# A change to a kernel

A Trainium2 kernel in raw Bass. Each change is traced through the code before it is run; then its result is given, and at the end why.

## The inputs

From the reference program:

~~~python
D_MODEL = 1024
BATCH = 1
SEQ = 256
DEPTH = 1
N_META = 16
BLOCK = 128
PAD_FRONT = BLOCK - N_META
N_HEADS = 8
QK_NOPE = 64
QK_ROPE = 32
V_DIM = 64
Q_LORA = 256
KV_LORA = 128
ROPE_THETA = 10000.0
ATTN_SCALE = (QK_NOPE + QK_ROPE) ** -0.5
ATTN_WIDTH = N_HEADS * V_DIM
CONV_DIM = 512
CONV_GROUPS = 8
CONV_W = 3
MIX_WIDTH = ATTN_WIDTH + CONV_DIM
IN_COLS = Q_LORA + KV_LORA + QK_ROPE + 3 * CONV_DIM
SPLITS = [Q_LORA, Q_LORA + KV_LORA, Q_LORA + KV_LORA + QK_ROPE,
          Q_LORA + KV_LORA + QK_ROPE + CONV_DIM, Q_LORA + KV_LORA + QK_ROPE + 2 * CONV_DIM]
N_GROUPS = 4
EXPERTS_PER_GROUP = 8
N_EXPERTS = N_GROUPS * EXPERTS_PER_GROUP
TOP_K = 2
D_FF = 256
EPS = 1e-6
NEG_INF = -1e30
CHUNK = 64
Q_BLOCK = 128
DA_HEADS = 4
DA_HEAD_DIM = 64
DA_V_DIM = 2 * DA_HEAD_DIM
DA_WIDTH = DA_HEADS * DA_V_DIM
ALIBI_MAX = 8.0
RET_HEADS = 4
RET_QK_DIM = 64
RET_V_DIM = 128
RET_WIDTH = RET_HEADS * RET_V_DIM
MIX_WIDTH_2 = DA_WIDTH + RET_WIDTH
DA_V_COLS = DA_WIDTH
def setup_inputs(seed=0):
    out = dict(first_inputs(seed))
    for name, value in second_inputs(seed + 1).items():
        if name != "x":
            out[name + "_2"] = value
    return out
def setup_inputs(seed=0):
    import zlib
    import numpy as np
    out = dict(_drawn_inputs(seed))
    spreads = {}
    factors = {'b_group_router': 3.972,
     'attn_norm_g_2': 2.908,
     'da_lambda_q2_2': 7.501,
     'da_lambda_k2_2': 5.629,
     'da_subln_g_2': 7.81,
     'ffn_norm_g_2': 3.974,
     'router_group_b_2': 8.0,
     'router_expert_b_2': 8.0,
     'final_norm_g_2': 8.045,
     'da_lambda_q1_2': 8.0}
    for name, (base, spread) in spreads.items():
        noise = np.random.default_rng([zlib.crc32(name.encode()), seed]).standard_normal(out[name].shape)
        drawn = base * np.exp(spread * noise) if base else spread * noise
        out[name] = __import__('jax').numpy.asarray(drawn.astype(out[name].dtype))
    for name, factor in factors.items():
        out[name] = (out[name] * factor).astype(out[name].dtype)
    return out
~~~

## The kernel

This version passes the check below. Parts that the changes do not touch are left out, as marked.

~~~python
from contextlib import ExitStack
import numpy as np
import concourse.bass as bass
from concourse import mybir
ALU = mybir.AluOpType
ACT = mybir.ActivationFunctionType
F32 = mybir.dt.float32
I32 = mybir.dt.int32
F32R = mybir.dt.float32r
AX = mybir.AxisListType.X
P = 128
D = 1024
KC = D // P
TOK = 256
TT = TOK // P
META = 16
COLS = META + TOK
EPS = 1e-6
NEG = -1e30
HEADS, NOPE, ROPE, VD = 8, 64, 32, 64
QK = NOPE + ROPE
QL, KVL = 256, 128
# ... lines 23 to 26 left out
DH = 4
DD = 64
DV = 128
LAMBDA_INIT = 0.2
LN_GAMMA = [float(np.log1p(-np.exp2(-5.0 - h))) for h in range(DH)]
# ... lines 32 to 37 stand in the diff
CH = 2048
def stream_of_phase_one(t):
# ... lines 40 to 82 left out
def two_block_kernel(nc, t, out):
    ctx = ExitStack()
    with ctx:
        def sb(name, shape, dt=F32):
            return ctx.enter_context(nc.sbuf_tensor(name, shape, dt))
# ... lines 88 to 107 left out
        def ev(name):
            name = SHARED[name][0] if name in SHARED else name
            if name not in events:
                events[name] = ctx.enter_context(nc.semaphore(name))
            return events[name]
# ... lines 113 to 119 left out
        xT = sb("xT", [P, KC, COLS])
        gain_row = sb("gain_row", [P, D])
        ident = sb("ident", [P, P])
        ones = sb("ones", [P, P])
        before = sb("before", [P, P])
        gk = sb("gk", [P, 4, KC])
        gq = sb("gq", [P, 2])
        gkv = sb("gkv", [P, 1])
        rows = sb("rows", [21, P])
        cols = sb("cols", [P, 21])
# ... lines 130 to 135 stand in the diff
        rounds_i = sb("rounds_i", [P, 2], I32)
        small = sb("small", [P, 640])
        ps = ctx.enter_context(nc.psum_tensor("ps", [P, 8, 512], F32))
# ... lines 139 to 153 left out
        tiny = carve(small)
# ... lines 155 to 186 left out
        r_c = tiny(1)
        slot_weight = tiny(1)
        ahead = tiny(3)
# ... lines 190 to 192 left out
        r_gm = tiny(2, 4)
        r_pen = tiny(2, 4)
# ... lines 195 to 205 stand in the diff
        kr = a(3, ROPE, start=1152)
        cqT = a(2, TOK)
# ... lines 208 to 213 left out
        pr = a(2, 4, COLS)
# ... lines 215 to 222 left out
        rtmp = a(HEADS, ROPE)
        mask = a(COLS)
# ... lines 225 to 232 stand in the diff
        y = m(D)
        wonehot = m(TT, P)
        comb = m(TT, EXPERTS)
        posm = m(TT, EXPERTS)
        routed = m(TT, EXPERTS)
        mask1 = m(TT, EXPERTS)
# ... lines 239 to 266 stand in the diff
        on_da = qdT.rearrange("p h t -> p (h t)").rearrange("p (t n) -> p t n", t=TT)
        on_r = kdT.rearrange("p h t -> p (h t)").rearrange("p (t n) -> p t n", t=TT)
# ... lines 269 to 273 left out
        chunk_used = ev("chunk_used")
        phase_one = stream_of_phase_one(t)
        phase_two = stream_of_phase_two(t)
        moes = [
            dict(tag="m1", gate=t["w_gate"], up=t["w_up"], down=t["w_down"], ff=256, gains=1),
            dict(tag="m2", gate=t["expert_w_gate_2"], up=t["expert_w_up_2"], down=t["expert_w_down_2"], ff=512,
                 gains=3),
        ]
        TURN = {"m1": 1, "m2": 2}
        EARLIER = {"m1": 0, "m2": PAIRS}
        n = len(phase_one)
        for cfg, after in zip(moes, (phase_two, [])):
# ... lines 286 to 300 left out
        def extra_rounds(eng, tag):
# ... lines 302 to 304 left out
            first = eng.value_load(rounds_i[0:1, 0:1], min_val=0, max_val=MAX_ROUNDS - 1)
# ... lines 306 to 308 left out
        def _(sp):
            def load(n0, spec, turn, per_turn):
                src, shape = spec
# ... lines 312 to 320 left out
            for cfg, rest in zip(moes, (phase_two, [])):
# ... lines 322 to 335 left out
                extra, earlier_x = extra_rounds(sp, tag)
# ... lines 337 to 357 left out
        def _(pool):
            def keep_where(v, op, fill, base, pattern, mult):
                return pool.affine_select(out=v, in_=v, compare_op=op, fill=fill, base=base, pattern=pattern,
                                          channel_multiplier=mult)
            pool.memset(ident[:, :], 0.0).then_inc(ev("g0"), 1)
            pool.memset(ones[:, :], 1.0).then_inc(ev("tables_ready"), 1)
# ... lines 364 to 366 left out
            keep_where(ident[:, :], ALU.not_equal, 1.0, 0, [[-1, P]], 1).then_inc(ev("tables_ready"), 1)
            keep_where(before[:, :], ALU.is_ge, 0.0, -1, [[1, P]], -1).then_inc(ev("tables_ready"), 1)
# ... lines 369 to 374 stand in the diff
            for j, name in enumerate(("pre_ffn_norm", "attn_norm_g_2", "ffn_norm_g_2")):
                pool.dma_start(gk[:, j + 1, :], t[name][0].rearrange("(p c) -> p c", c=KC))\
# ... lines 377 to 386 left out
            for j, name in enumerate(("da_lambda_q1_2", "da_lambda_q2_2", "da_lambda_k1_2", "da_lambda_k2_2")):
                pool.dma_start(lams[:, j, :], t[name].broadcast_to([P, DD])).then_inc(ev("lams_in"), 16)
            def squares_sum(src, dst, waits, tag, done):
                n = 0 if tag == "conv" else 2 * CC - 2
                for c in range(CC):
# ... lines 392 to 396 left out
                    if c:
                        add = pool.tensor_tensor(dst, dst, sq[:, 2, :], ALU.add)
# ... lines 399 to 407 left out
            def split_tokens(tag):
                for tt in range(TT):
                    pool.wait_ge(ev("xs_ready"), {"m1": 4, "m2": 8}[tag] + tt)
                    pool.tensor_copy(xs_high[:, tt, :].bitcast(F32R), xs[:, tt, :]).then_inc(ev("xs_high"), 1)
                    pool.wait_ge(ev("xs_high"), 2 * TURN[tag] - 1 + tt)
                    pool.tensor_tensor(xs_low[:, tt, :].bitcast(F32R), xs[:, tt, :], xs_high[:, tt, :], ALU.subtract)\
                        .then_inc(ev("xs_low"), 1)
            pool.wait_ge(*nth("mixed1", TT))
            pool.iota(dist_i, pattern=[[-1, TOK]], base=P, channel_multiplier=1).then_inc(ev("dist_i_ready"), 1)
            split_tokens("m1")
            pool.wait_ge(ev("dist_ready"), 1)
            pool.iota(dist_i, pattern=[[1, TOK]], base=0, channel_multiplier=-1).then_inc(ev("lag_i_ready"), 1)
            pool.wait_ge(ev("decay_raw"), DH)
            keep_where(decay, ALU.is_ge, 0.0, 0, [[0, DH], [1, TOK]], -1).then_inc(ev("decay_ready"), 1)
            split_tokens("m2")
        def products_done(cfg, n, j, sfx=""):
            if sfx:
                return ev(f"{cfg['tag']}_x_used"), n * cfg["per"] + j
            return chunk_used, n * cfg["per"] + (cfg["base"] + j)
# ... lines 427 to 433 stand in the diff
                act.activation(hT[:, 0:ff // P, :], ps[:, 6, 0:ff].rearrange("p (c s) -> p c s", s=P), ACT.Copy)\
# ... lines 435 to 454 stand in the diff
        def moe_vector(dve, cfg, chain):
            tag, ff, per = cfg["tag"], cfg["ff"], cfg["per"]
            ups = KC * ff // CH * 4
            def expert_cols(v, pair):
                return v[:, :, bass.ds(2 * pair, 2)].unsqueeze(3).broadcast_to([P, TT, 2, CAP])
            def slots():
# ... lines 461 to 473 stand in the diff
                dve.tensor_tensor(four(wonehot), expert_cols(posm, pair), slots(), ALU.is_equal)\
                    .then_inc(ev(f"wraw{sfx}"), 1)
# ... lines 476 to 488 stand in the diff
                dve.tensor_tensor(hs[:, 0:ff], sil[:, 0:ff], ps[:, 5, 0:ff], ALU.mult).then_inc(ev(f"h{sfx}"), 1)
            def take_scatter(n, sfx=""):
                dve.wait_ge(ev(f"scatp{sfx}"), n + 1)
                dve.tensor_reduce(slot_weight, ps[:, 7, 0:256], AX, ALU.max).then_inc(ev(f"scat{sfx}"), 1)
                dve.tensor_scalar(scat.bitcast(F32R), ps[:, 7, 0:256].rearrange("p (t s) -> p t s", s=P), 0.0, None,
                                  ALU.is_gt)\
                    .then_inc(ev(f"scat{sfx}"), 1)
            def take_y(n, sfx=""):
                dve.wait_ge(ev(f"y0p{sfx}"), n + 1)
                dve.wait_ge(ev(f"scat{sfx}"), n * 2 + 2)
                dve.tensor_scalar(y[:, 0:512], ps[:, 6, :], slot_weight, None, ALU.mult).then_inc(ev(f"y0{sfx}"), 1)
                for half in range(2):
                    v, high, low = (u_[:, 512 * half:512 * half + 512] for u_ in (y, y_high, y_low))
                    dve.wait_ge(ev(f"y{half}{sfx}"), n + 1)
# ... lines 503 to 576 stand in the diff
                        j += 2
                return j
            def turn_hidden(n, sfx=""):
                pe.wait_ge(ev(f"h{sfx}"), n + 1)
                for c in range(fc):
                    tr = pe.transpose(ps[:, 6, c * P:(c + 1) * P], hs[:, c:ff:fc], ident[:, :])
                tr.then_inc(ev(f"hTp{sfx}"), 1)
            def turn_weights(n, sfx=""):
                pe.wait_ge(ev(f"wonehot{sfx}"), n + 1)
                for tt in range(TT):
                    tr = pe.transpose(ps[:, 7, tt * P:(tt + 1) * P], wonehot[:, tt, :], ident[:, :])
                tr.then_inc(ev(f"scatp{sfx}"), 1)
            def down(get, used, j, n, sfx=""):
                pe.wait_ge(ev(f"hT{sfx}"), n + 1)
                for c0 in range(0, fc, 2):
                    chunks = get(j, (2, D))
                    for half in range(2):
                        if half == 1 and c0 == 0:
                            pe.wait_ge(ev(f"scat{sfx}"), n * 2 + 2)
                        for k in range(2):
                            for e in range(2):
                                mm = pe.matmul(ps[CAP * e:CAP * e + CAP, 6 + half, :],
                                               hT[:, c0 + k, CAP * e:CAP * e + CAP],
                                               chunks[e][:, k, 512 * half:512 * half + 512],
                                               start=(c0 + k == 0), stop=(c0 + k == fc - 1), skip_group_check=True)
                                if half == 1 and k == 1:
                                    mm.then_inc(used, 1)
                        if half == 0 and c0 + 2 == fc:
                            mm.then_inc(ev(f"y0p{sfx}"), 1)
                    j += 2
            def scatter(n, half, first, last, sfx=""):
                pe.wait_ge(ev(f"y_parts{sfx}"), n * 4 + (2 * half + 2))
                for part, v in enumerate((y_high, y_low)):
                    for tt in range(TT):
                        mm = pe.matmul(ps[:, 2 * tt + half, :], scat[:, tt, :].bitcast(F32R),
# ... lines 612 to 618 stand in the diff
                        views = []
                        for e in range(2):
                            slot, lap = (n0 + j + e) % RING, (n0 + j + e) // RING
                            pe.wait_ge(landed[slot], turn * (16 * (2 * per // RING)) + 16 * (lap + 1))
# ... lines 623 to 657 stand in the diff
            pe.wait_ge(ev("rounds"), TURN[tag])
# ... lines 659 to 684 stand in the diff
            def over(v, n):
                return v.unsqueeze(2).broadcast_to([P, TT, n])
            def first_of(values, top, hit, ids, lowest, mask_out, n):
                chain(dve.tensor_tensor(hit, values, over(top, n), ALU.is_ge))
                chain(dve.scalar_tensor_tensor(hit, hit, -64.0, ids, ALU.mult, ALU.add))
                chain(dve.tensor_reduce(lowest, hit, AX, ALU.min))
# ... lines 691 to 696 stand in the diff
            dve.tensor_tensor(r_gd, A, over(r_gmax, GROUPS), ALU.subtract).then_inc(ev("router_diff"), 1)
# ... lines 698 to 707 left out
            chain(dve.scalar_tensor_tensor(em, mask1, -2e30, em, ALU.mult, ALU.add))
            chain(dve.tensor_reduce(r_m2, em, AX, ALU.max))
# ... lines 710 to 715 stand in the diff
            dve.wait_ge(ev("router_exp"), 2 * TURN[tag])
# ... lines 717 to 722 left out
            chain(dve.tensor_tensor(comb, comb, e_t, ALU.add))
# ... lines 724 to 734 stand in the diff
            chain(dve.tensor_reduce(rnd[:, 3:4], rnd[:, 0:3], AX, ALU.add))
            dve.tensor_copy(rounds_i[:, TURN[tag] - 1:TURN[tag]], rnd[:, 3:4]).then_inc(ev("rounds"), 1)
        def route_scalar(act, tag):
            act.wait_ge(ev("router_pe"), 3 * TURN[tag] - 2)
            act.activation(lgT[0:36, :], ps[0:36, 6, 0:TOK], ACT.Identity, bias=br[:, :]).then_inc(ev("lgT"), 1)
            act.wait_ge(ev("router_diff"), 2 * TURN[tag] - 1)
            act.activation(r_ge, r_gd, ACT.Exp).then_inc(ev("router_exp"), 1)
            act.wait_ge(ev("router_diff"), 2 * TURN[tag])
            act.activation(r_e, r_dd, ACT.Exp).then_inc(ev("router_exp"), 1)
        def logits(pe, tag, tt):
            pe.wait_ge(ev("wr"), 32 * TURN[tag])
# ... lines 746 to 771 left out
        def mean_square(act, tag, tt, src, junk, wait, parts=P):
# ... lines 773 to 778 left out
        def one_over(dve, tag, tt, chain, parts=P):
# ... lines 780 to 814 left out
        def take_last_turned(act, tag, g):
            act.wait_ge(ev("turned"), STAGES_TURNED[tag] + 4)
            for k in range(4, KC):
                act.activation(xT[:, k, META + P:COLS], ps[:, TURN_BANKS[tag][3], (k - 4) * P:(k - 3) * P], ACT.Copy,
                               scale=gk[:, g, k:k + 1]).then_inc(ev("xT_scalar"), 1)
# ... lines 820 to 830 left out
        def _(act):
# ... lines 832 to 901 left out
            act.activation(fine_root, ps[:, 1, 0:4], ACT.Sqrt, bias=eps).then_inc(ev("fine_root"), 1)
            act.wait_ge(ev("fine_r"), 1)
            act.wait_ge(*nth("pcp", 2))
            for tt in range(TT):
                for half in range(2):
                    act.activation(mix[:, tt, 512 * half:512 * half + 512], ps[:, 2 + 2 * tt + half, :],
                                   ACT.Copy, scale=fine_r[:, 0, tt:tt + 1]).then_inc(ev("mixc"), 1)
# ... lines 909 to 912 left out
            act.dma_start(gain_row[:, :], t["post_ffn_norm"].broadcast_to([P, D])).then_inc(ev("gain_row"), 16)
# ... lines 914 to 929 stand in the diff
            for tt in range(TT):
# ... lines 931 to 938 left out
            for c in range(DH):
                act.wait_ge(*nth("kdp", c + 1))
                act.activation(kdT[:, c, :], ps[:, 4 + c, 0:TOK], ACT.Copy).then_inc(ev("kd_ready"), 1)
# ... lines 942 to 962 left out
            for tt in range(TT):
                for kind, bank in ((0, 1 + 2 * tt), (1, 2 + 2 * tt)):
# ... lines 965 to 971 left out
                    act.activation(hroot[:, tt, 4 * kind:4 * kind + 4], hss[:, tt, 4 * kind:4 * kind + 4], ACT.Sqrt,
                                   bias=eps).then_inc(ev("hroot"), 1)
# ... lines 974 to 993 left out
        def _(dve):
            count = [0]
            def chain(ins):
                count[0] += 1
                ins.then_inc(ev("vector_chain"), 1)
                dve.wait_ge(ev("vector_chain"), count[0])
# ... lines 1000 to 1010 left out
            take_first_turned(dve, 0)
# ... lines 1012 to 1020 stand in the diff
            chain(dve.tensor_scalar(turns_, ang, float(1 / (2 * np.pi)), None, ALU.mult))
            chain(dve.tensor_scalar(turns_, turns_, ROUNDER, None, ALU.add))
            chain(dve.tensor_scalar(turns_, turns_, ROUNDER, None, ALU.subtract))
            for part in (TWO_PI_HI, TWO_PI_MID, TWO_PI_LO):
                chain(dve.scalar_tensor_tensor(ang, turns_, -part, ang, ALU.mult, ALU.add))
# ... lines 1026 to 1033 stand in the diff
            chain(dve.tensor_copy(cs[:, :, half:ROPE], cs[:, :, 0:half]))
            dve.wait_ge(ev("zroot"), 1)
# ... lines 1036 to 1052 left out
            for tile in range(3):
                parts, bank, at = (P, tile, QL + KVL) if tile < TT else (META, 2, KVL)
# ... lines 1055 to 1075 left out
            for kb in range(3):
                parts = P if kb < 2 else META
                dve.wait_ge(*nth("vp", kb + 1))
                dve.tensor_copy(vtok[0:parts, kb, :], ps[0:parts, [6, 7, 0][kb], :]).then_inc(ev("v_ready"), 1)
            for c in range(CC):
# ... lines 1081 to 1083 left out
                dve.wait_ge(ev("u_ready"), c + 1)
                chain(dve.tensor_scalar(conv[:, c, :], u[:, c, META - 2:COLS - 2], cols[:, c:c + 1], None, ALU.mult))
# ... lines 1086 to 1092 stand in the diff
                if g >= 2:
                    dve.wait_ge(ev("pTp"), g - 1)
# ... lines 1095 to 1126 left out
            for tt in range(TT):
                dve.wait_ge(*nth("pap", tt + 1))
                part = mix[:, tt, :].rearrange("p (a b) -> p a b", a=2)
                dve.scalar_tensor_tensor(part, ps[:, (6, 0)[tt]:(8, 2)[tt], :], fine_r[:, 1, tt:tt + 1], part,
                                         ALU.mult, ALU.add).then_inc(ev("mixa"), 1)
# ... lines 1132 to 1136 left out
                dve.tensor_tensor(h[:, tt, :], h[:, tt, :], mix[:, tt, :], ALU.add).then_inc(ev("mixed1"), 1)
                one_over(dve, "n1", tt, chain)
# ... lines 1139 to 1150 stand in the diff
            chain(dve.tensor_copy(decay[:, 0, P:TOK], dist[:, P:TOK]))
            chain(dve.scalar_tensor_tensor(dist[:, P:TOK], decay[:, 0, P:TOK], -1.0, decay[:, 0, P:TOK], ALU.mult, ALU.max))
# ... lines 1153 to 1157 left out
            dve.tensor_copy(dist, dist_i).then_inc(ev("lag_ready"), 1)
            dve.wait_ge(ev("lams_in"), 64)
            chain(dve.tensor_tensor(lams[:, 0:2, :], lams[:, 0:2, :], lams[:, 2:4, :], ALU.mult))
# ... lines 1161 to 1166 stand in the diff
                one_over(dve, "o2", tt, chain)
                chain(dve.scalar_tensor_tensor(xs[:, tt, :].rearrange("p (a b) -> p a b", a=2), ps[:, 2 * tt:2 * tt + 2, :],
                                               rstd[:, tt:tt + 1], gain_row[:, :].rearrange("p (a b) -> p a b", a=2),
                                               ALU.mult, ALU.mult))
                dve.tensor_tensor(h[:, tt, :], h[:, tt, :], xs[:, tt, :], ALU.add).then_inc(ev("h_two"), 1)
# ... lines 1172 to 1176 left out
            for c in range(DH):
                dve.wait_ge(*nth("qdp", c + 1))
                dve.tensor_copy(qdT[:, c, :], ps[:, c, 0:TOK]).then_inc(ev("qd_ready"), 1)
# ... lines 1180 to 1210 left out
            for tt in range(TT):
                for kind, bank in ((0, 1 + 2 * tt), (1, 2 + 2 * tt)):
# ... lines 1213 to 1218 left out
                    last = dve.tensor_tensor(hd, ps[:, bank, :].rearrange("p (h e) -> p h e", h=DH),
                                             r_.unsqueeze(2).broadcast_to([P, DH, DV]), ALU.mult)
                    if kind:
                        chain(last)
                        dve.wait_ge(*nth("gr_ready", tt + 1))
                        last = dve.tensor_tensor(dst, dst, gr[:, tt, :], ALU.mult)
# ... lines 1225 to 1237 left out
            for tt in range(TT):
                hv = h[:, tt, :].rearrange("p (a b) -> p a b", a=2)
                dve.tensor_tensor(hv, ps[:, 2 * tt:2 * tt + 2, :], hv, ALU.add).then_inc(ev("h_four"), 1)
# ... lines 1241 to 1245 left out
        @block.tensor
        def _(pe):
# ... lines 1248 to 1254 stand in the diff
                for tile in range(3):
                    parts, lo, c0 = (P, META + tile * P, 0) if tile < TT else (META, 0, QL)
# ... lines 1257 to 1261 left out
                mm.then_inc(chunk_used, 1)
# ... lines 1263 to 1306 left out
            for kb in range(3):
                parts = P if kb < 2 else META
# ... lines 1309 to 1341 left out
            def weigh_values(g):
# ... lines 1343 to 1360 left out
                for hh in range(4):
                    head = h0 + hh
                    half = NOPE * (head % 2)
# ... lines 1364 to 1536 left out
_OUTS = [((1, 256, 1024), 'float32')]
# ... lines 1538 to 1548 left out
    shape, dtype = _OUTS[0]
# ... lines 1550 to 1553 left out
~~~

## The check

Each version is built for the chip and then run in the instruction-level simulator with its race detector on. The run must end, and the outputs must be finite and agree with the reference within bounds. A version can fail by a data race, a semaphore race, a deadlock, NaN or inf, wrong values, a read of memory that it has not written, or a refusal by the build. The simulator fills memory that was never written with NaN and refuses most reads of bytes that still belong to an earlier tile.

## Change 1, to the kernel above

~~~diff
--- before.py
+++ after.py
@@ -32,6 +32,7 @@
 SLOPES = [float(np.exp2(-8.0 * (h + 1) / DH)) for h in range(DH)]
 GROUPS, PER_GROUP, EXPERTS = 4, 8, 32
 CAP = 64
+SLOTS = 2 * TOK
 PAIRS = EXPERTS // 2
 MAX_ROUNDS = TOK // CAP
 RING = 12
@@ -130,6 +131,9 @@
         lams = sb("lams", [P, 4, DD])
         iota_i = sb("iota_i", [P, CAP], I32)
         iota = sb("iota", [P, CAP])
+        from_one = sb("from_one", [P, SLOTS])
+        first_slot = sb("first_slot", [P, EXPERTS + 1])
+        starts_i = sb("starts_i", [P, EXPERTS], I32)
         slot_no = sb("slot_no", [P, CAP])
         wr = sb("wr", [P, KC, 36])
         br = sb("br", [36, 1])
@@ -195,11 +199,13 @@
         hss = tiny(2, 8)
         hroot = tiny(2, 8)
         hrs = tiny(2, 8)
+        top8 = tiny(TT, 8)
         pos_i = sb("pos_i", [P, 4], I32)
         with nc.sbuf_tensor("work", [P, 17664], F32) as work:
             pass
-        sb("under_parts", [P, 10240])
-        parts = sb("parts", [P, 2 * D + TT * P + 2 * TT * D + TT * 2 * P])
+        UNDER = 12288
+        sb("under_parts", [P, UNDER])
+        parts = sb("parts", [P, 2 * TT * D + TT * SLOTS])
         a = carve(work)
         zq = a(3, 384)
         sq = a(3, TOK, start=0)
@@ -225,8 +231,10 @@
         pT = qs.rearrange("p t h d -> p (t h d)").rearrange("p (k h c) -> p k h c", k=3, h=4)
         meta = attnT.rearrange("p c t -> p (c t)")[0:META, :]
         metan = conv.rearrange("p c t -> p (c t)")[0:META, :]
+        from_one_i = pr.rearrange("p a b c -> p (a b c)")[:, 0:SLOTS].bitcast(I32)
         m = carve(work)
-        xgT = m(KC, 2 * P)
+        xgP = m(KC, SLOTS + CAP)
+        xg2 = m(2, KC, P)
         sil = m(512)
         hs = m(512)
         hT = m(4, P)
@@ -239,28 +247,29 @@
         mask2 = m(TT, EXPERTS)
         em = m(TT, EXPERTS)
         e_t = m(TT, EXPERTS)
-        lg = m(TT, 36)
-        assert 2048 + 512 * 3 + 1024 + 256 + 7 * 64 + 72 <= 5632
-        lgT = m(TOK, start=17664 - TOK)
+        slot_of = m(TT, EXPERTS)
+        bias = m(DH, TOK)
+        decay = m(DH, TOK)
+        dist = m(TOK)
+        assert 4608 + 2048 + 1536 + 1024 + 256 + 8 * 64 + 2048 + 256 <= UNDER
+        lg = m(TT, 36, start=KC * (SLOTS + CAP))
+        lgT = m(TOK)
+        dist_i = y[:, 0:TOK].bitcast(I32)
         exact = carve(parts)
-        y_high = exact(D)
+        xs_high = exact(TT, D)
+        xs_low = exact(TT, D)
+        onehot = exact(TT, SLOTS)
+        y_high = exact(D, start=0)
         y_low = exact(D)
         scat = exact(TT, P)
-        xs_high = exact(TT, D)
-        xs_low = exact(TT, D)
-        onehot = exact(TT, 2 * P)
-        assert 10240 + parts.shape[1] <= 17664 - TOK
+        assert UNDER + parts.shape[1] <= 17664
+        spare = (xT[:, :, :].rearrange("p c t -> p (c t)")[:, 0:CH], work[:, 14592:14592 + CH])
         b = carve(work)
-        bias = b(DH, TOK, start=5632)
-        decay = b(DH, TOK)
-        dist = b(TOK)
-        dist_i = work[:, 5632 + 2048 + 256:5632 + 2048 + 512].bitcast(I32)
-        spare = (xT[:, :, :].rearrange("p c t -> p (c t)")[:, 0:CH], work[:, 8192:8192 + CH])
-        qdT = b(DH, TOK, start=8192)
+        qdT = b(DH, TOK, start=5120)
         kdT = b(DH, TOK)
         rT = b(4, TOK)
         vda = b(TT, 512)
-        vr = b(TT, 512)
+        vr = b(TT, 512, start=UNDER)
         gr = b(TT, 512)
         sd1 = b(8, TOK)
         sd0 = b(8, P)
@@ -369,6 +378,7 @@
             keep_where(mask, ALU.is_ge, NEG, META + P, [[-1, COLS]], 1).then_inc(ev("tables_ready"), 1)
             pool.iota(iota_i[:, :], pattern=[[1, CAP]], base=0, channel_multiplier=0).then_inc(ev("tables_ready"), 1)
             pool.iota(pos_i[:, 3:4], pattern=[[1, 1]], base=0, channel_multiplier=1).then_inc(ev("tables_ready"), 1)
+            pool.iota(from_one_i, pattern=[[1, SLOTS]], base=1, channel_multiplier=0).then_inc(ev("tables_ready"), 1)
             for j in range(ROPE // 2):
                 f = np.float32(1.0) / np.float32(10000.0) ** np.float32(2.0 * j / ROPE)
                 pool.memset(freq[:, j:j + 1], float(f)).then_inc(ev("tables_ready"), 1)
@@ -427,7 +437,20 @@
         def moe_scalar(act, cfg):
             tag, ff, per = cfg["tag"], cfg["ff"], cfg["per"]
             gates = KC * ff // CH * 2
-            def pair(n, m, sfx=""):
+            turn = TURN[tag] - 1
+            def take_gathered(f):
+                act.wait_ge(ev("gathered"), KC * turn + f + 1)
+                act.activation(xgP[:, f, 0:SLOTS], ps[:, 4 + f % 4, :], ACT.Copy, scale=gk[:, cfg["gains"], f:f + 1])\
+                    .then_inc(ev("xgP_odd"), 1)
+            def window(e):
+                return bass.ds(act.value_load(starts_i[0:1, bass.ds(e, 1)], min_val=0, max_val=SLOTS), CAP)
+            def bring(pair, buf, done):
+                for e in range(2):
+                    act.activation(xg2[:, buf, :, CAP * e:CAP * e + CAP], xgP[:, :, window(2 * pair + e)], ACT.Copy)\
+                        .then_inc(done, 1)
+            def pair(n, m, sfx="", bring_next=None):
+                if bring_next is not None:
+                    bring(*bring_next, ev("xg"))
                 act.wait_ge(*products_done(cfg, m, gates, sfx))
                 act.activation(sil[:, 0:ff], ps[:, 4, 0:ff], ACT.Silu).then_inc(ev(f"sil{sfx}"), 1)
                 act.wait_ge(ev(f"hTp{sfx}"), n + 1)
@@ -435,20 +458,34 @@
                     .then_inc(ev(f"hT{sfx}"), 1)
                 act.wait_ge(*products_done(cfg, m, per, sfx))
                 act.activation(y[:, 512:1024], ps[:, 7, :], ACT.Copy, scale=slot_weight).then_inc(ev(f"y1{sfx}"), 1)
+            take_gathered(1)
+            take_gathered(3)
+            act.wait_ge(ev("placed"), 5 * TURN[tag])
+            second = window(1)
+            for half in range(2):
+                act.wait_ge(ev("xgP_even"), 4 * turn + 2 * half + 2)
+                act.wait_ge(ev("xgP_odd"), 4 * turn + 2 * half + 2)
+                act.activation(xg2[:, 0, 4 * half:4 * half + 4, CAP:2 * CAP], xgP[:, 4 * half:4 * half + 4, second],
+                               ACT.Copy).then_inc(ev("xg"), 1)
+                if half == 0:
+                    take_gathered(5)
+                    take_gathered(7)
+            first = EARLIER[tag]
             for p0, turns in LOOPS:
-                first = EARLIER[tag] + p0
                 if turns == 1:
                     for k in range(2):
-                        pair(first + k, p0 + k)
+                        pair(first + p0 + k, p0 + k, "", (p0 + k + 1, (k + 1) % 2) if p0 + k + 1 < PAIRS else None)
                 else:
                     with act.Fori(0, turns) as i:
                         for k in range(2):
-                            pair(i * 2 + (first + k), i * 2 + (p0 + k))
+                            pair(i * 2 + (first + p0 + k), i * 2 + (p0 + k), "", (i * 2 + (p0 + k + 1), (k + 1) % 2))
             act.wait_ge(ev("rounds"), TURN[tag])
             extra, earlier_x = extra_rounds(act, tag)
             with act.If(extra > 0):
                 with act.Fori(0, extra) as r:
+                    act.wait_ge(ev(f"{tag}_slots"), r * 3 + 3)
                     with act.Fori(0, PAIRS) as q:
+                        bring(q, 0, ev("xg_x"))
                         pair(earlier_x * 2 + (r * PAIRS + q), r * PAIRS + q, "_x")
             act.activation(ahead[:, TURN[tag] - 1:TURN[tag]], eps, ACT.Sqrt)
             act.wait_ge(ev("experts_summed"), earlier_x * 2 + extra * PAIRS + TURN[tag])
@@ -461,13 +498,6 @@
                 return slot_no[:, :].unsqueeze(1).unsqueeze(1).broadcast_to([P, TT, 2, CAP])
             def four(v):
                 return v.rearrange("p t (e s) -> p t e s", e=2)
-            def build_onehot(q, g, sfx=""):
-                if not isinstance(g, int) or g > 0:
-                    dve.wait_ge(ev(f"xgp{sfx}"), g * 4)
-                dve.tensor_tensor(onehot.bitcast(F32R).rearrange("p t (e s) -> p t e s", e=4),
-                                  posm[:, :, bass.ds(4 * q, 4)].unsqueeze(3).broadcast_to([P, TT, 4, CAP]),
-                                  slot_no[:, :].unsqueeze(1).unsqueeze(1).broadcast_to([P, TT, 4, CAP]), ALU.is_equal)\
-                    .then_inc(ev(f"onehot{sfx}"), 1)
             def build_weighted(pair, n, sfx=""):
                 if not isinstance(n, int) or n > 0:
                     dve.wait_ge(ev(f"scatp{sfx}"), n)
@@ -476,13 +506,10 @@
                 dve.wait_ge(ev(f"wraw{sfx}"), n + 1)
                 dve.tensor_tensor(four(wonehot), four(wonehot), expert_cols(comb, pair), ALU.mult)\
                     .then_inc(ev(f"wonehot{sfx}"), 1)
-            def take_gathered(g, sfx=""):
-                for b in range(4):
-                    dve.wait_ge(ev(f"xgp{sfx}"), g * 4 + (b + 1))
-                    gain = gk[:, cfg["gains"], 2 * b:2 * b + 2].unsqueeze(2).broadcast_to([P, 2, 2 * P])
-                    dve.tensor_tensor(xgT[:, 2 * b:2 * b + 2, :],
-                                      ps[:, 6 + b % 2, :].rearrange("p (c s) -> p c s", s=2 * P),
-                                      gain, ALU.mult).then_inc(ev(f"xg{sfx}"), 1)
+            def take_gathered(f):
+                dve.wait_ge(ev("gathered"), KC * (TURN[tag] - 1) + f + 1)
+                dve.tensor_scalar(xgP[:, f, 0:SLOTS], ps[:, 4 + f % 4, :], gk[:, cfg["gains"], f:f + 1], None, ALU.mult)\
+                    .then_inc(ev("xgP_even"), 1)
             def hidden(n, m, sfx=""):
                 dve.wait_ge(ev(f"sil{sfx}"), n + 1)
                 dve.wait_ge(*products_done(cfg, m, ups, sfx))
@@ -503,74 +530,70 @@
                     dve.tensor_copy(high.bitcast(F32R), v).then_inc(ev(f"y_parts{sfx}"), 1)
                     dve.wait_ge(ev(f"y_parts{sfx}"), n * 4 + (2 * half + 1))
                     dve.tensor_tensor(low.bitcast(F32R), v, high, ALU.subtract).then_inc(ev(f"y_parts{sfx}"), 1)
-            def two_pairs(q, last):
-                for odd in range(2):
-                    p = q * 2 + odd
-                    n = q * 2 + (EARLIER[tag] + odd)
-                    build_weighted(p, n)
-                    if odd and not last:
-                        build_onehot(q + 1, q + (EARLIER[tag] // 2 + 1))
-                    hidden(n, p)
-                    if odd and not last:
-                        take_gathered(q + (EARLIER[tag] // 2 + 1))
-                    take_scatter(n)
-                    take_y(n)
-            build_onehot(0, EARLIER[tag] // 2)
+            def one_pair(p, n):
+                build_weighted(p, n)
+                hidden(n, p)
+                take_scatter(n)
+                take_y(n)
+            for f in range(0, KC, 2):
+                take_gathered(f)
+            if tag == "m2":
+                weigh_experts(dve, tag, chain)
             count_rounds(dve, tag, chain)
-            take_gathered(EARLIER[tag] // 2)
-            two_pairs(0, False)
-            with dve.Fori(0, PAIRS // 2 - 2) as i:
-                two_pairs(i + 1, False)
-            two_pairs(PAIRS // 2 - 1, True)
+            one_pair(0, EARLIER[tag])
+            with dve.Fori(1, PAIRS) as p:
+                one_pair(p, p + EARLIER[tag])
             dve.wait_ge(ev("rounds"), TURN[tag])
             extra, earlier_x = extra_rounds(dve, tag)
             with dve.If(extra > 0):
                 with dve.Fori(0, extra) as r:
-                    dve.wait_ge(ev("experts_summed"), TURN[tag])
+                    dve.wait_ge(ev("experts_summed"), r * PAIRS + (earlier_x * 2 + TURN[tag]))
                     dve.tensor_scalar(slot_no[:, :], slot_no[:, :], float(CAP), None, ALU.add)\
                         .then_inc(ev(f"{tag}_slots"), 1)
-                    with dve.Fori(0, PAIRS // 2) as q:
-                        dve.wait_ge(ev(f"{tag}_slots"), r + 1)
-                        g = earlier_x + (r * (PAIRS // 2) + q)
-                        build_onehot(q, g, "_x")
-                        take_gathered(g, "_x")
-                        for odd in range(2):
-                            n = g * 2 + odd
-                            build_weighted(q * 2 + odd, n, "_x")
-                            hidden(n, r * PAIRS + (q * 2 + odd), "_x")
-                            take_scatter(n, "_x")
-                            take_y(n, "_x")
+                    dve.tensor_scalar(first_slot[:, :], first_slot[:, :], float(CAP), float(SLOTS), ALU.add, ALU.min)\
+                        .then_inc(ev(f"{tag}_slots"), 1)
+                    dve.wait_ge(ev(f"{tag}_slots"), r * 3 + 2)
+                    dve.tensor_copy(starts_i[:, :], first_slot[:, 0:EXPERTS]).then_inc(ev(f"{tag}_slots"), 1)
+                    with dve.Fori(0, PAIRS) as q:
+                        n = earlier_x * 2 + (r * PAIRS + q)
+                        build_weighted(q, n, "_x")
+                        hidden(n, r * PAIRS + q, "_x")
+                        take_scatter(n, "_x")
+                        take_y(n, "_x")
             dve.wait_ge(ev("experts_summed"), earlier_x * 2 + extra * PAIRS + TURN[tag])
         def moe_tensor(pe, cfg):
             tag, ff, per = cfg["tag"], cfg["ff"], cfg["per"]
             fc = ff // P
             rows_ = CH // ff
-            def gather(g, part, sfx="", free=None):
-                if part == 0:
-                    pe.wait_ge(ev(f"onehot{sfx}"), g + 1)
-                for b in range(2):
-                    if free is not None:
-                        pe.wait_ge(ev(f"y{b}"), free + 1)
-                    if part == 1:
-                        pe.wait_ge(ev(f"xg{sfx}"), g * 4 + (b + 1))
-                    for c in range(2):
-                        feature = 4 * part + 2 * b + c
-                        for k, v in enumerate((xs_high, xs_low)):
-                            for tt in range(TT):
-                                mm = pe.matmul(ps[:, 6 + b, c * 2 * P:(c + 1) * 2 * P],
-                                               v[:, tt, feature::KC].bitcast(F32R), onehot[:, tt, :].bitcast(F32R),
-                                               start=(k + tt == 0), stop=(k + tt == 2))
-                    mm.then_inc(ev(f"xgp{sfx}"), 1)
-            def gates_and_ups(get, used, g, odd, sfx=""):
-                pe.wait_ge(ev(f"xg{sfx}"), g * 4 + 4)
+            turn_ = TURN[tag] - 1
+            def gather():
+                for f in range(KC):
+                    if f == 0:
+                        pe.wait_ge(ev("onehot"), TT * TURN[tag])
+                    if f == 3:
+                        pe.wait_ge(ev("placed"), 5 * TURN[tag])
+                    if f >= 4:
+                        pe.wait_ge(ev("xgP_odd" if f % 2 else "xgP_even"), 4 * turn_ + (f - 4) // 2 + 1)
+                    for k, v in enumerate((xs_high, xs_low)):
+                        for tt in range(TT):
+                            mm = pe.matmul(ps[:, 4 + f % 4, :], v[:, tt, f::KC].bitcast(F32R),
+                                           onehot[:, tt, :].bitcast(F32R), start=(k + tt == 0), stop=(k + tt == 2))
+                    mm.then_inc(ev("gathered"), 1)
+            def gates_and_ups(get, used, n, odd, first=False, sfx=""):
+                if not first:
+                    pe.wait_ge(ev(f"xg{sfx}"), n * 2 + 2)
                 j = 0
                 for which in range(2):
                     for k0 in range(0, KC, rows_):
                         chunks = get(j, (rows_, ff))
+                        if first and which == 0 and k0 % 4 == 0:
+                            pe.wait_ge(ev("xg"), n * 2 + (2 if k0 + rows_ > 4 else 1))
                         for k in range(rows_):
                             for e in range(2):
-                                mm = pe.matmul(ps[CAP * e:CAP * e + CAP, 4 + which, 0:ff],
-                                               xgT[:, k0 + k, P * odd + CAP * e:P * odd + CAP * e + CAP], chunks[e][:, k, :],
+                                slots = xg2[:, odd, k0 + k, CAP * e:CAP * e + CAP]
+                                if first and e == 0:
+                                    slots = xgP[:, k0 + k, 0:CAP]
+                                mm = pe.matmul(ps[CAP * e:CAP * e + CAP, 4 + which, 0:ff], slots, chunks[e][:, k, :],
                                                start=(k0 + k == 0), stop=(k0 + k == KC - 1), skip_group_check=True)
                                 if k == rows_ - 1:
                                     mm.then_inc(used, 1)
@@ -612,7 +635,7 @@
                                        v[:, 512 * half:512 * half + 512].bitcast(F32R),
                                        start=first and part == 0, stop=last and part == 1, skip_group_check=True)
                 return mm
-            def two_pairs(q, q_first, turn, first, last):
+            def two_pairs(q, q_first, turn, first):
                 def getter(odd):
                     n0 = cfg["base"] + (2 * q_first + odd) * per
                     def get(j, shape):
@@ -623,35 +646,26 @@
                             views.append(chunk_view(slot, shape))
                         return views
                     return get
-                g = q + EARLIER[tag] // 2
                 for odd in range(2):
                     n = q * 2 + (EARLIER[tag] + odd)
-                    first_pair, ahead = first and not odd, odd and not last
+                    first_pair = first and not odd
                     if not first_pair:
                         done = q * 2 + (EARLIER[tag] + odd - 1)
                     opens = tag == "m2" and first and odd
-                    j = gates_and_ups(getter(odd), chunk_used, g, odd)
-                    if ahead:
-                        gather(g + 1, 0, free=q * 2 + EARLIER[tag])
+                    j = gates_and_ups(getter(odd), chunk_used, n, odd, first_pair)
                     if not first_pair:
                         scatter(done, 0, opens, False)
-                    if ahead:
-                        gather(g + 1, 1)
-                        pe.wait_ge(ev("xg"), g * 4 + 7)
                     turn_hidden(n)
                     if not first_pair:
                         scatter(done, 1, opens, False)
-                    if ahead:
-                        pe.wait_ge(ev("xg"), g * 4 + 8)
                     turn_weights(n)
                     down(getter(odd), chunk_used, j, n)
             pe.wait_ge(ev("xs_low"), TT * TURN[tag])
-            for part in range(2):
-                gather(EARLIER[tag] // 2, part)
-            two_pairs(0, 0, 0, True, False)
+            gather()
+            two_pairs(0, 0, 0, True)
             with pe.Fori(0, PAIRS // 2 - 2) as i:
-                two_pairs(i + 1, 1, i, False, False)
-            two_pairs(PAIRS // 2 - 1, PAIRS // 2 - 1, 0, False, True)
+                two_pairs(i + 1, 1, i, False)
+            two_pairs(PAIRS // 2 - 1, PAIRS // 2 - 1, 0, False)
             for half in range(2):
                 mm = scatter(EARLIER[tag] + PAIRS - 1, half, False, True)
             mm.then_inc(ev("experts_summed"), 1)
@@ -659,26 +673,22 @@
             extra, earlier_x = extra_rounds(pe, tag)
             with pe.If(extra > 0):
                 with pe.Fori(0, extra) as r:
-                    with pe.Fori(0, PAIRS // 2) as q:
-                        g = earlier_x + (r * (PAIRS // 2) + q)
+                    with pe.Fori(0, PAIRS) as q:
+                        n = earlier_x * 2 + (r * PAIRS + q)
                         used = ev(f"{tag}_x_used")
-                        for part in range(2):
-                            gather(g, part, "_x")
-                        for odd in range(2):
-                            n = g * 2 + odd
-                            def get(j, shape):
-                                turn = r * PAIRS + (q * 2 + odd)
-                                for e in range(2):
-                                    pe.wait_ge(ev(f"{tag}_x_landed{e}"), (turn * (per // 2) + (j // 2 + 1)) * 16)
-                                return [spare[e][:, 0:shape[0] * shape[1]].rearrange("p (a b) -> p a b", b=shape[1])
-                                        for e in range(2)]
-                            j = gates_and_ups(get, used, g, odd, "_x")
-                            turn_hidden(n, "_x")
-                            turn_weights(n, "_x")
-                            down(get, used, j, n, "_x")
-                            for half in range(2):
-                                mm = scatter(n, half, False, True, "_x")
-                            mm.then_inc(ev("experts_summed"), 1)
+                        def get(j, shape):
+                            turn = r * PAIRS + q
+                            for e in range(2):
+                                pe.wait_ge(ev(f"{tag}_x_landed{e}"), (turn * (per // 2) + (j // 2 + 1)) * 16)
+                            return [spare[e][:, 0:shape[0] * shape[1]].rearrange("p (a b) -> p a b", b=shape[1])
+                                    for e in range(2)]
+                        j = gates_and_ups(get, used, n, 0, sfx="_x")
+                        turn_hidden(n, "_x")
+                        turn_weights(n, "_x")
+                        down(get, used, j, n, "_x")
+                        for half in range(2):
+                            mm = scatter(n, half, False, True, "_x")
+                        mm.then_inc(ev("experts_summed"), 1)
         def route(dve, tag, chain):
             A = lg[:, :, 0:GROUPS]
             E = lg[:, :, GROUPS:36]
@@ -691,6 +701,7 @@
                 chain(dve.tensor_tensor(mask_out, hit, over(lowest, n), ALU.is_equal))
             ids4 = iota[:, 0:GROUPS].unsqueeze(1).broadcast_to([P, TT, GROUPS])
             ids32 = iota[:, 0:EXPERTS].unsqueeze(1).broadcast_to([P, TT, EXPERTS])
+            chain(dve.memset(first_slot[:, 0:1], 0.0))
             dve.wait_ge(ev("router_pe"), 3 * TURN[tag] - 1)
             chain(dve.tensor_copy(lg, ps[:, 7, 0:72].rearrange("p (t e) -> p t e", t=TT)))
             chain(dve.tensor_reduce(r_gmax, A, AX, ALU.max))
@@ -710,6 +721,9 @@
             dve.tensor_tensor(r_dd, r_m2, r_m1, ALU.subtract).then_inc(ev("router_diff"), 1)
             first_of(em, r_m2, e_t, ids32, r_i2, mask2, EXPERTS)
             dve.tensor_tensor(routed, mask1, mask2, ALU.add).then_inc(ev("routed"), 1)
+        def weigh_experts(dve, tag, chain):
+            def over(v, n):
+                return v.unsqueeze(2).broadcast_to([P, TT, n])
             dve.wait_ge(ev("router_exp"), 2 * TURN[tag] - 1)
             chain(dve.tensor_reduce(r_gsum, r_ge, AX, ALU.add))
             chain(dve.reciprocal(r_gw, r_gsum))
@@ -724,11 +738,25 @@
         def place(dve, tag, chain):
             dve.wait_ge(ev("router_pe"), 3 * TURN[tag])
             pos = ps[:, 7, 128:192].rearrange("p (t e) -> p t e", t=TT)
+            chain(dve.tensor_tensor_scan(first_slot[:, 1:EXPERTS + 1], ones[:, 0:EXPERTS], ps[:, 7, 192:224], 0.0,
+                                         ALU.mult, ALU.add))
+            first = first_slot[:, 0:EXPERTS].unsqueeze(1).broadcast_to([P, TT, EXPERTS])
+            chain(dve.scalar_tensor_tensor(slot_of, pos, 1.0, first, ALU.add, ALU.add))
+            chain(dve.tensor_tensor(slot_of, slot_of, routed, ALU.mult))
+            for tt in range(TT):
+                chain(dve.max(top8[:, tt, :], slot_of[:, tt, :]))
+            for tt in range(TT):
+                chain(dve.tensor_scalar(onehot[:, tt, :].bitcast(F32R), from_one[:, :], top8[:, tt, 0:1], None,
+                                        ALU.is_equal))
+                dve.scalar_tensor_tensor(onehot[:, tt, :].bitcast(F32R), from_one[:, :], top8[:, tt, 1:2],
+                                         onehot[:, tt, :], ALU.is_equal, ALU.add).then_inc(ev("onehot"), 1)
             chain(dve.scalar_tensor_tensor(posm, pos, 1.0, routed, ALU.add, ALU.mult))
+            dve.tensor_reduce(r_c, ps[:, 7, 192:224], AX, ALU.max).then_inc(ev("placed"), 1)
+            dve.tensor_copy(starts_i[:, :], first_slot[:, 0:EXPERTS]).then_inc(ev("placed"), 1)
+            dve.memset(xgP[:, :, SLOTS:SLOTS + CAP], 0.0).then_inc(ev("placed"), 1)
             dve.tensor_scalar(posm, posm, -1.0, None, ALU.add).then_inc(ev("placed"), 1)
             dve.tensor_copy(slot_no[:, :], iota[:, :]).then_inc(ev("placed"), 1)
-            dve.tensor_reduce(r_c, ps[:, 7, 192:224], AX, ALU.max).then_inc(ev("placed"), 1)
-            dve.wait_ge(ev("placed"), 3 * TURN[tag])
+            dve.wait_ge(ev("placed"), 5 * TURN[tag])
         def count_rounds(dve, tag, chain):
             for k in range(1, MAX_ROUNDS):
                 chain(dve.tensor_scalar(rnd[:, k - 1:k], r_c, float(CAP * k), None, ALU.is_gt))
@@ -914,16 +942,16 @@
             take_last_turned(act, "n1", 1)
             act.wait_ge(ev("br"), 32)
             route_scalar(act, "m1")
-            for tt in range(TT):
-                act.wait_ge(chunk_used, 16)
-                act.activation(sil[:, 256 * tt:256 * tt + 256], ps[:, 4 + tt, 0:256], ACT.Silu).then_inc(ev("sh_sil"), 1)
-            act.wait_ge(ev("sh_hTp"), 1)
-            act.activation(hT, ps[:, 6, :].rearrange("p (c s) -> p c s", s=P), ACT.Copy).then_inc(ev("sh_hT"), 1)
             act.wait_ge(ev("lag_ready"), 1)
             for hh in range(DH):
                 act.activation(decay[:, hh, :], dist, ACT.Exp, scale=LN_GAMMA[hh]).then_inc(ev("decay_raw"), 1)
             act.wait_ge(ev("lam_a"), 1)
             act.activation(lam_b, lam_a, ACT.Exp).then_inc(ev("lam_b"), 1)
+            for tt in range(TT):
+                act.wait_ge(chunk_used, 16)
+                act.activation(sil[:, 256 * tt:256 * tt + 256], ps[:, 4 + tt, 0:256], ACT.Silu).then_inc(ev("sh_sil"), 1)
+            act.wait_ge(ev("sh_hTp"), 1)
+            act.activation(hT, ps[:, 6, :].rearrange("p (c s) -> p c s", s=P), ACT.Copy).then_inc(ev("sh_hT"), 1)
             act.wait_ge(ev("router_pe"), 1)
             load_router(act, "router_group_w_2", "router_group_b_2", "router_expert_w_2", "router_expert_b_2")
             moe_scalar(act, moes[0])
@@ -1012,9 +1040,9 @@
             dve.wait_ge(ev("pos_in"), 32)
             chain(dve.tensor_copy(posf[:, 0:2], pos_i[:, 0:2]))
             chain(dve.tensor_scalar(posf[:, 0:2], posf[:, 0:2], float(META), None, ALU.add))
-            dve.wait_ge(ev("tables_ready"), 6 + ROPE // 2)
+            dve.wait_ge(ev("tables_ready"), 7 + ROPE // 2)
             chain(dve.tensor_copy(posf[:, 2:3], pos_i[:, 3:4]))
-            dve.wait_ge(ev("tables_ready"), 6 + ROPE // 2)
+            dve.wait_ge(ev("tables_ready"), 7 + ROPE // 2)
             half = ROPE // 2
             chain(dve.tensor_tensor(ang, posf.unsqueeze(2).broadcast_to([P, 3, half]),
                                     freq.unsqueeze(1).broadcast_to([P, 3, half]), ALU.mult))
@@ -1026,8 +1054,9 @@
             chain(dve.tensor_scalar(ang, ang, 3.1415925, -3.1415925, ALU.min, ALU.max))
             chain(dve.tensor_scalar(turns_, ang, -1.0, None, ALU.mult))
             dve.tensor_tensor(turns_, turns_, ang, ALU.max).then_inc(ev("ang_ready"), 2)
-            dve.wait_ge(ev("tables_ready"), 6 + ROPE // 2)
+            dve.wait_ge(ev("tables_ready"), 7 + ROPE // 2)
             chain(dve.tensor_copy(iota[:, :], iota_i[:, :]))
+            chain(dve.tensor_copy(from_one[:, :], from_one_i))
             dve.wait_ge(*nth("sin_ready", 1))
             chain(dve.tensor_scalar(sn[:, :, 0:half], sn[:, :, half:ROPE], -1.0, None, ALU.mult))
             dve.wait_ge(*nth("cos_ready", 1))
@@ -1086,7 +1115,7 @@
                 for w in (1, 2):
                     chain(dve.scalar_tensor_tensor(conv[:, c, :], u[:, c, META - 2 + w:COLS - 2 + w],
                                                    cols[:, 4 * w + c:4 * w + c + 1], conv[:, c, :], ALU.mult, ALU.add))
-            dve.wait_ge(ev("tables_ready"), 6 + ROPE // 2)
+            dve.wait_ge(ev("tables_ready"), 7 + ROPE // 2)
             def mask_and_max(g):
                 b_, keys = g % 2, SC_KEYS[g // 2]
                 dve.wait_ge(ev("scp"), g + 1)
@@ -1139,12 +1168,7 @@
                 dve.tensor_scalar(xs[:, tt, :], h[:, tt, :], rstd[:, tt:tt + 1], None, ALU.mult).then_inc(ev("xs_ready"), 1)
             take_turned(dve, "n1", 1, 1)
             route(dve, "m1", chain)
-            for tt in range(TT):
-                dve.wait_ge(ev("sh_sil"), tt + 1)
-                dve.wait_ge(chunk_used, 16)
-                dve.tensor_tensor(hs[:, 256 * tt:256 * tt + 256], sil[:, 256 * tt:256 * tt + 256],
-                                  ps[:, 4 + tt, 256:512], ALU.mult).then_inc(ev("sh_h"), 1)
-            place(dve, "m1", chain)
+            weigh_experts(dve, "m1", chain)
             dve.wait_ge(*nth("dist_i_ready", 1))
             chain(dve.tensor_copy(dist, dist_i))
             chain(dve.tensor_scalar(decay[:, 0, 0:P], dist[:, 0:P], 1.0, None, ALU.mult))
@@ -1161,6 +1185,12 @@
             dve.tensor_reduce(lam_a, lams[:, 0:2, :], AX, ALU.add).then_inc(ev("lam_a"), 1)
             dve.wait_ge(ev("lam_b"), 1)
             chain(dve.scalar_tensor_tensor(lam, lam_b[:, 0:1], LAMBDA_INIT, lam_b[:, 1:2], ALU.add, ALU.subtract))
+            for tt in range(TT):
+                dve.wait_ge(ev("sh_sil"), tt + 1)
+                dve.wait_ge(chunk_used, 16)
+                dve.tensor_tensor(hs[:, 256 * tt:256 * tt + 256], sil[:, 256 * tt:256 * tt + 256],
+                                  ps[:, 4 + tt, 256:512], ALU.mult).then_inc(ev("sh_h"), 1)
+            place(dve, "m1", chain)
             moe_vector(dve, moes[0], chain)
             dve.wait_ge(ev("gain_row"), 32)
             for tt in range(TT):
@@ -1248,7 +1278,7 @@
             def chunk(n, spec):
                 pe.wait_ge(landed[n % RING], 16 * (n // RING + 1))
                 return chunk_view(n % RING, spec[1])
-            pe.wait_ge(ev("tables_ready"), 6 + ROPE // 2)
+            pe.wait_ge(ev("tables_ready"), 7 + ROPE // 2)
             turn_first_tokens(pe)
             for j in range(2):
                 w = chunk(j, phase_one[j])
~~~

### Trace

1. Hunks in order.
- Constant `SLOTS` = 512.
- New SBUF tensors `from_one`, `first_slot`, `starts_i`, plus `top8` in `small`; `UNDER` = 12288; `parts` resized.
- `from_one_i` is a view on `pr`.
- The `m` carve gains `xgP` (8×576), `xg2` (2×8×128) and `slot_of`, and takes in `bias`, `decay` and `dist`. `lg`/`lgT` move to offset 4608, `dist_i` onto `y`, `y_high`/`y_low`/`scat` over `xs_high`/`xs_low`, and `qdT` to 5120.
- Pool adds one iota on `tables_ready`; the printed waits go from 6 to 7.
- ACT: `take_gathered` for odd features, `window`, `bring`, and the `xg` increments.
- DVE: `take_gathered` for even features, `one_pair`, new extra rounds.
- PE: one `gather` into banks 4 to 7, and `gates_and_ups` with a `first` path.
- `route` is split by `weigh_experts`; `place` gains the scan, max and onehot, with `placed` now 5 per turn.
- The ACT and DVE preludes of m1 are reordered.

2. Layout. The `m` sizes are 4608+2048+1536+1024+256+512+1024+1024+256 = 12288, exactly `UNDER`. `parts` holds 4096+1024 = 5120, ending at 17408. `qdT`, `kdT`, `rT` and `vda` cover 5120 to 9216 and stop short of `bias` at 9984, so they do not overwrite bias and decay. `vr` at 12288, then `gr`, `sd1` and `sd0` end at 17408. `lg` overlaps `xg2`, but ACT first writes half 0 of `xg2` after `act.wait_ge(ev("placed"), 5 * TURN[tag])`, which follows the router on DVE. The space total cannot be formed; growth is about 2.3 KB of new tensors less 1 KB. No overlap fault appears.

3. Do the new `place` operands hold? The scan reads ones from SBUF and `ps[:, 7, 192:224]`, a single PSUM tensor input, which the Trainium skill's PSUM page requires. `first_slot[:, 0:1]` is zeroed in `route`, and columns 1 to 32 are written by the chained scan. `slot_of` = (pos+1+first)·routed, so the two largest of `top8` are a token's two slots, numbered from 1; `from_one` counts from 1. Each `onehot` row is an is_equal followed, after `chain`, by a second is_equal plus add. The values are right.

4. `placed` counts: `r_c`, `starts_i`, the `xgP` tail memset, `posm`, `slot_no` = 5. `wait_ge(ev("placed"), 5 * TURN[tag])` agrees. The tail at 512:576 is zero, and a start of at most 512 plus 64 ends at 576, inside `xgP`.

5. Can the reordered m1 prelude stall? ACT waits `lag_ready` after `route_scalar`. DVE reaches it after `weigh_experts`, whose exps ACT has already issued. Pool's second iota needs `dist_ready`, which comes before. `sh_sil` then follows `lam_b` on both sides. No cycle.

6. Gather by hand, turn m1 (`turn_` = 0). f = 0, 1, 2 use banks 4, 5, 6; f = 3 uses bank 7 after `placed` ≥ 5. f = 4 reuses bank 4 after `xgP_even` ≥ 1; f = 5 needs odd ≥ 1; f = 6 even ≥ 2; f = 7 odd ≥ 2. Each wait covers the evacuation of the same bank's previous feature. Good for f = 0 to 3; the readers of f = 4 to 7 must be covered by something after the gather.

7. What covers them in m1? `rows_` = 2048//256 = 8. At k0 = 0 the first pair waits `n * 2 + (2 if k0 + rows_ > 4 else 1)` = 2. ACT gives the second `xg` increment only after `xgP_even` ≥ 4 and `xgP_odd` ≥ 4, so all eight evacuations precede the gate matmuls in bank 4. Closed for m1.

8. The same in m2: ff = 512, `rows_` = 4, n = 16, `turn` = 1. At k0 = 0, k0 + rows_ = 4, not above 4, so PE waits `xg` ≥ 33. ACT gives 33 after `xgP_even` ≥ 4·1+0+2 = 6 and `xgP_odd` ≥ 6. Even counts 5 and 6 are f = 0 and 2; f = 4 would be 7. The gate matmul then writes `ps[CAP * e:CAP * e + CAP, 4 + which, 0:ff]` with which = 0: bank 4. Bank 4 last received feature 4 from the gather, and DVE reads it in `take_gathered(4)`: `dve.tensor_scalar(xgP[:, f, 0:SLOTS], ps[:, 4 + f % 4, :], ...)`.

9. Is there another path from that read to the PE write? PE's last gather waits in m2 are f = 6 on even ≥ 6 and f = 7 on odd ≥ 6; neither reaches even 7. `get` waits only `landed`, a weight DMA. ACT's 33rd `xg` increment comes before its `take_gathered(5)` in program order, so it carries nothing of f = 4. The first PE wait implying even ≥ 7 is `xg` ≥ 34 at k0 = 4, after the k0 = 0 gate matmuls for both experts have written bank 4. The read and the write are therefore unordered. The PSUM page says a TensorE write and a VectorE read of one bank and quadrant must be kept apart by semaphore. The time PE spends on f = 5 to 7 makes an actual overlap unlikely, but it is not an ordering.

10. Bank 5, the ups, starts after both k0 values of which = 0, hence after `xg` ≥ 34: closed. Banks 6 and 7 are next written by `turn_hidden` and `turn_weights`, later still: closed.

11. `bring` overwrites buffer (p+1)%2, last read by pair p−1. ACT ended that pair with `products_done(cfg, m, per, sfx)`, so its matmuls are complete. `xg` counts 2 per pair and m2 begins at 32: consistent.

12. Extra rounds: `slots` steps 3 per round, and ACT waits r·3+3. DVE rewrites `starts_i` only after `experts_summed` reaches r·PAIRS + earlier pairs + TURN, so ACT's loads are past. `y_high` over `xs_high` is written after `h`, which follows the gather on PE. Spare `work[14592:...]` overlaps `xs_low` and `onehot`; the SP lines that load it are left out.

13. Weighing. The first fault met is in m2's first pair: PE's gate write to bank 4 is unordered with DVE's evacuation of feature 4, because a wait split in halves for the features also serves, and too weakly, for the bank. It exists on every schedule for a detector that goes by ordering; values would probably be right. Nothing in m1 fails earlier in the printed lines. The forecast is a data race on PSUM bank 4.

Verdict before the run: it fails with a data race (chance of passing: 22 in 100).

### Result

The version failed with a data race.

~~~text
PsumBankConflict: PSUM bank conflict (core 0): PE WRITE(ps) and the earlier DVE READ(ps) both use PSUM bank 4, partitions 0-31, and nothing orders them: the earlier instruction is DVE instruction #463 and engine PE is only synchronized with DVE instructions through #462.
Prior Instruction I-2591 : DVE TensorScalarPtr wait:S[gathered]>=13 out=[dt.float32@work_set+2304:[[17664, 128], [1, 512]]] in=[dt.float32@ps_set+2048:[[4096, 128], [1, 512]], dt.float32@gk_set+28:[[32, 128], [1, 1]]] op0=AluOpType.mult reverse0=False op1=AluOpType.bypass reverse1=False apply_transpose=False is_tensor_scalar_addr=False is_scalar_tensor_tensor=False is_tensor_tensor_scan=False negate_second_output=False  update:S[xgP_even]++1
Current Instruction I-4388 :  PE Matmult wait:S[xg]>=33 out=[dt.float32@ps_set+2048:[[4096, 64], [1, 512]]] in=[dt.float32@ring_set+18432:[[24576, 128], [1, 512]], dt.float32@work_set:[[17664, 128], [1, 64]]] start_tensor_calc=True stop_tensor_calc=False tile_size=(128, 64) tile_position=(0, 0) 
~~~

## Trying a fix

Steps 8 and 9 found this fault. I-2591 (`gathered` ≥ 13) is DVE's read of feature 4 in m2, #463, whose increment makes `xgP_even` 7. I-4388 is the first gate matmul behind `xg` ≥ 33, which covers only 6. The repair waits for that seventh increment.

~~~diff
--- before.py
+++ after.py
@@ -587,4 +587,6 @@
                     for k0 in range(0, KC, rows_):
                         chunks = get(j, (rows_, ff))
+                        if first and which == 0 and k0 == 0:
+                            pe.wait_ge(ev("xgP_even"), 4 * turn_ + 3)
                         if first and which == 0 and k0 % 4 == 0:
                             pe.wait_ge(ev("xg"), n * 2 + (2 if k0 + rows_ > 4 else 1))
~~~

The new count is 3 in m1 and 7 in m2, exactly after DVE's read of feature 4 from bank 4. DVE needs only gathers already issued by PE, so no cycle arises. Bank 5 stays behind `xg` ≥ 34, and the half split of `xg` is kept. No space changes. The remaining risk is a fault in m2's later pairs or in the extra rounds, whose SP loads are left out; m1 ran the same ordinary pairs first. Chance of passing: 82 in 100.

The patched version passed the check.

The pass confirms that one wait closes the bank 4 race; the patched version was not run on a chip. It cures the fault and gives up only m2's chance to start the k0 = 0 gate matmuls before feature 4 is evacuated. In m1 the wait adds no order, since `xg` ≥ 2 follows `xgP_even` ≥ 4. The forecast's "Bank 5 stays behind `xg` ≥ 34" holds for m2; in m1 the count is 2.

## Why change 1 failed

A wait for a consumer's input does not by itself free the PSUM bank that the consumer writes. The change gathers into banks 4 to 7, and the gates write bank 4, so the first gate matmul needs both orders. Before the change the gathers used banks 6 and 7, and the gates waited for all four `xg` increments of their gather.

The Trainium skill's PSUM page says that a TensorE write and a VectorE access of one bank and quadrant at the same time raise `PSUM_COLLISION` and may return wrong data. Whether the two would overlap on a chip is unclear.

The trace in hindsight. The forecast of a data race was right, and steps 8 and 9 decided it.

Step 2 is false in "less 1 KB": the two pads go from 10240+6912 = 17152 to 12288+5120 = 17408 words, 1 KiB more, beside 2308 bytes of new tensors. The build evidently fitted.

Step 9's "makes an actual overlap unlikely" is a timing guess that no run tested. Step 5 rests partly on left-out lines around `dist_ready`, and step 12 leaves the SP loads open; the patched version shows that neither stops the check there. Whether the extra rounds were run is not printed.

To carry over. When a wait is split so that an early part opens the first matmuls, check that it also covers the last reader of the PSUM bank they write, and count it separately for each configuration, here `rows_` 8 and 4.
